# A change to a kernel

A Trainium2 kernel in raw Bass. Each change is traced through the code before it is run; then its result is given, and at the end why.

## The inputs

From the reference program:

~~~python
D_MODEL = 1024
BATCH = 1
SEQ = 1024
DEPTH = 2
DEC_BATCH = 8
DEC_SEQ = 8
PAST_LEN = 1024
PAGE_SIZE = 128
HEAD_DIM = 64
A_HEADS = 16
A_KV_HEADS = 4
A_GROUP = A_HEADS // A_KV_HEADS
A_WINDOW = 128
A_Q_W = A_HEADS * HEAD_DIM
A_KV_W = A_KV_HEADS * HEAD_DIM
A_QKV_WIDTH = A_Q_W + 2 * A_KV_W
B_SLOTS = 8
B_PATTERNS = ((128, 1), (512, 4), (2048, 16))
B_N_GROUPS = len(B_PATTERNS)
B_HEADS = B_N_GROUPS * B_SLOTS
B_MAX_WINDOW = max(w for w, _ in B_PATTERNS)
D_FF = -(-8 * D_MODEL // (3 * 256)) * 256
N_A_LAYERS = DEPTH // 2
N_B_LAYERS = DEPTH - N_A_LAYERS
BLOCK = 128
EPS = 1e-6
NEG = -1e30
kernel_name = 'yoco_swa_sink_dilated_decode_step'
_drawn_inputs = setup_inputs
def setup_inputs(seed: int = 0) -> dict:
    key = jax.random.key(seed)
    ks = jax.random.split(key, 18)
    wa = min(A_WINDOW, PAST_LEN)
    wb = min(B_MAX_WINDOW, PAST_LEN)
    def nrm(k, shape, scale=1.0):
        return scale * jax.random.normal(k, shape, jnp.float32)
    return {
        'x_prompt': nrm(ks[0], (BATCH, SEQ, D_MODEL)),
        'x_sample': nrm(ks[1], (DEC_BATCH, DEC_SEQ, D_MODEL)),
        'cache_a_k': nrm(ks[2], (N_A_LAYERS, DEC_BATCH, wa, A_KV_HEADS, HEAD_DIM)),
        'cache_a_v': nrm(ks[3], (N_A_LAYERS, DEC_BATCH, wa, A_KV_HEADS, HEAD_DIM)),
        'cache_b_k': nrm(ks[4], (DEC_BATCH, wb, B_SLOTS, HEAD_DIM)),
        'cache_b_v': nrm(ks[5], (DEC_BATCH, wb, B_SLOTS, HEAD_DIM)),
        'g_attn': 1.0 + nrm(ks[6], (DEPTH, D_MODEL), 0.05),
        'g_ffn': 1.0 + nrm(ks[7], (DEPTH, D_MODEL), 0.05),
        'w_qkv_a': nrm(ks[8], (N_A_LAYERS, D_MODEL, A_QKV_WIDTH), D_MODEL ** -0.5),
        'sinks_a': nrm(ks[9], (N_A_LAYERS, A_HEADS), 0.5),
        'w_o_a': nrm(ks[10], (N_A_LAYERS, A_Q_W, D_MODEL), A_Q_W ** -0.5),
        'g_kv': 1.0 + nrm(ks[11], (D_MODEL,), 0.05),
        'w_kv_s': nrm(ks[12], (D_MODEL, 2 * B_SLOTS * HEAD_DIM), D_MODEL ** -0.5),
        'w_q_b': nrm(ks[13], (N_B_LAYERS, D_MODEL, B_HEADS * HEAD_DIM), D_MODEL ** -0.5),
        'w_o_b': nrm(ks[14], (N_B_LAYERS, B_SLOTS * HEAD_DIM, D_MODEL), (B_SLOTS * HEAD_DIM) ** -0.5),
        'w_gate_up': nrm(ks[15], (DEPTH, D_MODEL, 2 * D_FF), D_MODEL ** -0.5),
        'w_down': nrm(ks[16], (DEPTH, D_FF, D_MODEL), D_FF ** -0.5),
        'g_final': 1.0 + nrm(ks[17], (D_MODEL,), 0.05),
    }
def setup_inputs(seed=0):
    import zlib
    import numpy as np
    out = dict(_drawn_inputs(seed))
    spreads = {}
    factors = {}
    for name, (base, spread) in spreads.items():
        noise = np.random.default_rng([zlib.crc32(name.encode()), seed]).standard_normal(out[name].shape)
        drawn = base * np.exp(spread * noise) if base else spread * noise
        out[name] = __import__('jax').numpy.asarray(drawn.astype(out[name].dtype))
    for name, factor in factors.items():
        out[name] = (out[name] * factor).astype(out[name].dtype)
    return out
~~~

## The kernel

This version passes the check below. Parts that the changes do not touch are left out, as marked.

~~~python
import numpy as np
import concourse.bass as bass
from concourse import mybir
from concourse.alu_op_type import AluOpType as ALU
F32 = mybir.dt.float32
F32R = mybir.dt.float32r
ACT = mybir.ActivationFunctionType
P = 128
DM = 1024
SEQ = 1024
NEWB, NEWT = 8, 8
NEW = NEWB * NEWT
TOK = SEQ + NEW
KT = DM // P
# ... lines 15 to 17 left out
PATTERNS = ((128, 1), (512, 4), (2048, 16))
NG = len(PATTERNS)
DFF = -(-8 * DM // (3 * 256)) * 256
FT = DFF // P
PAST = 1024
EPS = 1e-6
NEG = -1e30
SCALE = HD ** -0.5
UNSCALE = 1.0 / SCALE
CH = ((0, 384), (384, 384), (768, TOK - 768))
MT = -(-TOK // P)
# ... lines 29 to 34 stand in the diff
    out = [("kA", 2, KT), ("vA", 2, KT), ("qA", 8, KT), ("oA", 8, KT)]
    for l in range(2):
        if l == 1:
            out += [("kB", 4, KT), ("vB", 4, KT), ("qB", 12, KT), ("oB", 8, 4)]
        for c, n in enumerate(FCH):
            out += [(f"gu{l}{c}", 2 * n, KT), (f"dn{l}{c}", 8, n)]
    return out
class Plan:
    def __init__(self):
        self.first, self.groups, self.count, self.depth, self.order = {}, {}, {}, {}, []
        self.scaled = {}
# ... lines 46 to 53 left out
    def end(self, name):
        return self.first[name] + self.count[name]
    def next(self, name):
        at = self.order.index(name) + 1
# ... lines 58 to 60 left out
PLAN = Plan()
def program(nc, t):
    from contextlib import ExitStack
    ctx = ExitStack()
    with ctx:
        base = [16512]
        def at(name, shape, off, dt=F32):
            return nc.alloc_sbuf_tensor_at(name, shape, dt, offset=off)
        def take(nbytes):
            off = base[0]
# ... lines 71 to 73 left out
        XT = at("XT", [P, KT * TOK], take(KT * W4))
        o_xh, o_xl = take(KT * W4 + 256), take(KT * W4 + 256)
        XH = at("XH", [P, KT * TOK + 64], o_xh, F32R)
# ... lines 77 to 81 left out
        IDN = at("IDN", [P, P], take(512))
        ONES = at("ONES", [P, P], take(512))
        GAIN = at("GAIN", [P, 6 * KT], take(4 * 6 * KT))
# ... lines 85 to 90 left out
        SM = at("SM", [P, 96], take(384))
        R = base[0]
# ... lines 93 to 98 left out
        RB = at("RB", [P, TOK], R + 71680)
        SQS = at("SQS", [P, MT * P], R + 76032)
        YT = at("YT", [P, KT, TOK], R)
# ... lines 102 to 118 left out
        KB = at("KB", [P, 4 * SEQ], R + 49152)
        QNB = at("QNB", [P, 12, NEW], R + 65536)
        KNB = at("KNB", [P, 4, NEW], R + 68608)
        VNB = at("VNB", [P, 512], R + 69632)
        VST = at("VST", [P, MT, 512], R)
        VG = [at("VG0", [P, 8, 512], o_xh), at("VG1", [P, 8, 512], o_xh + 16384)]
        KP = [at("KP4", [P, 4 * SEQ], o_xl), at("KP16", [P, 4 * SEQ], o_xl + 16384)]
        TAB = [at("TAB1", [P, 8, 256], o_raw), at("TAB4", [P, 8, 256], R + 49152), at("TAB16", [P, 8, P], R + 57344)]
        UST = [at("UST0", [P, UROW], o_xh + 32768), at("UST1", [P, UROW], o_xl + 32768)]
        KC = at("KC", [P, 2, 4, KEPT], R)
# ... lines 129 to 135 stand in the diff
        OM = at("OM", [P, 512], o_xl + 21920)
        OS = at("OS", [P, P], o_xl + 34400)
        PNB = at("PNB", [P, KEPT + NEW], o_xl + 23968)
# ... lines 139 to 145 stand in the diff
            kc0 kc1 vc0 vc1 tsb sb_tab sb_stage sb_zero sb_s sb_ttr sb_exp sb_p sb_tr sb_evA sb_evD sb_pv sb_os sb_otr sb_oh sb_ol
            turn mg0 mg1 m_min m_d m_w m_sum m_c m_add m_om m_tr m_hi m_lo rows_out copies""".split()
        S = {n: ctx.enter_context(nc.semaphore("s_" + n)) for n in names}
        xin = [ctx.enter_context(nc.semaphore(f"s_xin{k}")) for k in range(KT)]
        block = ctx.enter_context(nc.Block())
        ds = bass.ds
        def bank_parts(j):
            return ((PS[:, 3 * j:3 * j + 2, 0:384], 0, 768), (PS[:, 3 * j + 2:3 * j + 3, 0:CH[2][1]], 768, CH[2][1]))
        def like(ap, j_cols):
            return ap.rearrange("p (c n) -> p c n", c=2 if j_cols == 768 else 1)
        def loop(eng, lo, hi, body):
            if hi - lo == 1:
                body(lo)
            elif hi > lo:
                with eng.Fori(lo, hi, 1) as i:
                    body(i)
        def groups_done(eng, name):
            for j in range(2):
                eng.wait_ge(S[f"free{j}"], PLAN.groups[name] + PLAN.count[name] // 2)
        def keys_of(b):
            w = t["bk_in"]
            w = w[b] if isinstance(b, int) else w[ds(b, 1)].rearrange("b f k -> (b f) k")
            return w.rearrange("(c p) k -> p c k", p=P)[:, :, 0:KEPT]
        def values_of(b):
            w = t["bv_in"]
            w = w[b] if isinstance(b, int) else w[ds(b, 1)].rearrange("b k d -> (b k) d")
            return w.rearrange("(c p) d -> p c d", p=P)[:, 0:6]
        def copies(sp, c):
            sp.dma_start(t["bkS"][c], t["bk_in"][c, :, NEWT:PAST]).then_inc(S["copies"], 16)
            sp.dma_start(t["bvS"][c], t["bv_in"][c, NEWT:PAST, :]).then_inc(S["copies"], 16)
# ... lines 176 to 182 stand in the diff
                    d = dst[b, h] if isinstance(b, int) else dst[ds(b, 1), h]
                    if g == 2:
                        for r in range(2):
                            dd = d[r] if isinstance(b, int) else d[:, r].rearrange("b i d -> (b i) d")
                            sp.dma_start(dd, UST[h][64 * r:64 * r + 64, :]).then_inc(S[f"ust{h}"], 16)
# ... lines 188 to 194 stand in the diff
                src = PS[:, 3 * j + c, 0:w].rearrange("p (i r) -> p r i", r=r)
                rb = RB[:, 384 * c:384 * c + w].rearrange("p (i r) -> p r i", r=r)
                nc.vector.tensor_tensor(q[:, :, 384 * c // r:(384 * c + w) // r], src, rb, ALU.mult)
            nc.vector.tensor_tensor(QNB[:, n, :], PS[:, 3 * j + 2, 256:320], RB[:, SEQ:TOK], ALU.mult).then_inc(S[f"free{j}"], 1)
# ... lines 199 to 204 left out
        def v_phase(eng, s, which, dst, is_act):
            for m in range(0 if is_act else 1, MT, 2):
                if m == MT - 1:
                    eng.wait_ge(S["slab"], s + 2)
                else:
                    eng.wait_ge(S["vps"], (MT - 1) * which + m + 1)
                if is_act:
                    nc.scalar.activation(dst(m), PS[:, m % 6, 0:256], ACT.Copy, scale=RST[:, m:m + 1]).then_inc(S["vev_act"], 1)
                else:
                    nc.vector.tensor_scalar(dst(m), PS[:, m % 6, 0:256], RST[:, m:m + 1], None, ALU.mult).then_inc(S["vev_dve"], 1)
        def raw_count(s, j):
            return (s - j) // 2 + 1 if isinstance(s, int) else (s - j + 2) // 2
        PLAN_S = [0, 4, 7, 11, 14]
        PLAN_H = [[1, 7, 13, 18], [23, 29, 35, 40]]
        @block.sync
        def _(sp):
            def slab(s, j, nk, src):
# ... lines 222 to 225 left out
            def slabs(name, w, skip=0):
                s0, n, nk = PLAN.first[name], PLAN.count[name], PLAN.depth[name]
                def pair(i):
                    for j in range(2):
                        src = w[2 * i + j] if isinstance(i, int) else w[ds(2 * i + j, 1)].rearrange("a p n -> (a p) n")
# ... lines 231 to 256 left out
            sp.wait_ge(S["wl"], PLAN.end("qB"))
            sp.dma_start(TAB[0][:], t["tabB1"]).then_inc(S["tab1"], 16)
            sp.wait_ge(S["slab"], PLAN.end("qB"))
# ... lines 260 to 265 left out
            store_u(sp, 0, t["u"][0].rearrange("(b h p) d -> b h p d", h=2, p=P), 0)
            sp.wait_ge(S["score"], 64 + 32)
            sp.wait_ge(S["kperm"], 8)
            sp.wait_ge(S["rows_out"], 80)
            sp.dma_start(TAB[1][:], t["tabB4"]).then_inc(S["tab4"], 16)
            sp.dma_start(TAB[2][:], t["tabB16"]).then_inc(S["tab16"], 16)
            sp.wait_ge(S["pv"], 64 + 32)
            v16 = vrow[0:SEQ].rearrange("(i n r) d -> r i n d", r=2, n=8)
# ... lines 274 to 300 stand in the diff
                copies(sp, 4 + c)
# ... lines 302 to 308 stand in the diff
            sp.wait_ge(S["rows_out"], 16 * 5)
        @block.gpsimd
        def _(pool):
            nc.gpsimd.memset(EPSB[:], EPS).then_inc(S["eps"], 1)
# ... lines 313 to 315 left out
            def scale(name, gain, lo=0, hi=None):
                s0, n = PLAN.first[name], PLAN.count[name]
                def pair(i):
                    for j in range(2):
# ... lines 320 to 323 left out
                        nc.gpsimd.tensor_tensor(w, w, g, ALU.mult).then_inc(S["scaled"], 1)
# ... lines 325 to 328 left out
            def stage(src, u):
# ... lines 330 to 369 left out
            def stage_b(g, i):
                for u in range(8):
                    pool.wait_ge(S["score"], 64 + 32 * g + 8 * i + u - 7)
                    stage(QB[:, ds((4 * g + u % 4) * SEQ + (2 * i + u // 4) * P, P)], u)
            def reorder(p, x):
                r = PATTERNS[1 + x][1]
                nc.gpsimd.tensor_copy(KP[x][:, ds(p * SEQ, SEQ)].rearrange("p (r i) -> p r i", r=r),
                                      KB[:, ds(p * SEQ, SEQ)].rearrange("p (i r) -> p r i", r=r)).then_inc(S["kperm"], 1)
            def stage_keys(i, first=False):
                for u in range(8):
                    if not first:
                        pool.wait_ge(S["score"], 64 + 8 * i + u - 7)
                    stage(QB[:, ds((u % 4) * SEQ + (2 * i + u // 4) * P, P)], u)
                    if u % 4 == 3:
                        x = u // 4
                        pool.wait_ge(S["stage"], 64 + 8 * i + u + 1)
                        reorder(i, x)
                        pool.wait_ge(S["kperm"], 2 * i + x + 1)
            pool.wait_ge(S["slab"], PLAN.end("qB"))
            stage_keys(0, True)
# ... lines 390 to 396 stand in the diff
            def sample(b, first, merged=None):
                if not first:
                    pool.wait_ge(S["sb_s"], b)
                if merged is not None:
                    pool.wait_ge(S["m_om"], merged)
                for kk in range(2):
                    src = QNB[64 * kk:64 * kk + 64, :, ds(b * NEWT, NEWT)]
                    dst = SQN[64 * kk:64 * kk + 64, :, :, 8 * kk:8 * kk + 8].rearrange("p g a n -> p (g a) n")
                    nc.gpsimd.tensor_copy(dst, src).then_inc(S["sb_stage"], 1)
            def merge(b, j, staged):
# ... lines 407 to 409 left out
                for g in range(NG):
                    u = MG[j][:, g, 0:512].rearrange("p (h d) -> p h d", h=8)
                    nc.gpsimd.tensor_tensor(u, u, c[:, 8 * g:8 * g + 8, :], ALU.mult).then_inc(S["m_add"], 1)
                pool.wait_ge(S["m_add"], 4 * b + 3)
                nc.gpsimd.tensor_tensor(MG[j][:, 0, 0:512], MG[j][:, 0, 0:512], MG[j][:, 1, 0:512], ALU.add).then_inc(S["m_add"], 1)
                pool.wait_ge(S["m_add"], 4 * b + 4)
                if not (isinstance(b, int) and b == 0):
                    pool.wait_ge(S["m_tr"], b)
                nc.gpsimd.tensor_tensor(OM[:], MG[j][:, 0, 0:512], MG[j][:, 2, 0:512], ALU.add).then_inc(S["m_om"], 1)
# ... lines 419 to 423 left out
            def pair(i):
                sample(2 * i + 1, False, 2 * i)
                merge(2 * i, 0, 2 * i + 2)
                sample(2 * i + 2, False, 2 * i + 1)
                merge(2 * i + 1, 1, 2 * i + 3)
            loop(pool, 1, 3, pair)
            sample(7, False, 6)
            merge(6, 0, 8)
# ... lines 432 to 437 stand in the diff
                s, nk = PLAN.first[name] + x, PLAN.depth[name]
                if not (isinstance(s, int) and s < 2):
                    act.wait_ge(S["slab"], s - 1)
                if name[:2] in ("oA", "oB", "dn"):
                    act.wait_ge(S[f"raw{j}"], 16 * raw_count(s, j))
                else:
                    act.wait_ge(S["scaled"], PLAN.scaled[name] + x + 1)
                nc.scalar.copy(WH[:, j, 0:nk * P], RAW[:, j, 0:nk * P]).then_inc(S["wh"], 1)
            def t_phase(name, evac, prefetch=True):
                s0, n = PLAN.first[name], PLAN.count[name]
                def pair(i, last=False):
                    for j in range(2):
                        if not last:
                            split_hi(name, 2 * i + j + 2, j)
                        elif prefetch and PLAN.next(name):
                            split_hi(PLAN.next(name), j, j)
                        if evac:
                            evac(i, j, s0 + 2 * i + j)
                loop(act, 0, n // 2 - 1, pair)
                pair(n // 2 - 1, True)
# ... lines 458 to 460 left out
            def squares(norm, k, j):
                q = KT * norm + k
                if not (isinstance(k, int) and q < 2):
                    act.wait_ge(S["sqs"], q - 1)
                nc.scalar.activation(SQ[:, j, :], XT[:, ds(k * TOK, TOK)], ACT.Square).then_inc(S["sq"], 1)
            def high(k):
# ... lines 467 to 478 stand in the diff
                    nc.scalar.activation(RB[:, a:a + w], PS[:, 6 + c % 2, 0:w], ACT.Sqrt, bias=EPSB[:],
                                         scale=1.0 / DM).then_inc(S["std"], 1)
                if columns:
                    act.wait_ge(S["sums"], PLAN_S[norm] + 4)
                    nc.scalar.activation(STD[:], PS[:, 7, 0:MT], ACT.Sqrt, bias=EPSB[:], scale=1.0 / DM).then_inc(S["std"], 1)
            start("kA")
            for k in range(KT):
                act.wait_ge(xin[k], 16)
                high(k)
                squares(0, k, k % 2)
            act.wait_ge(S["eps"], 1)
            roots(0, True)
            t_phase("kA", None)
            act.wait_ge(S["rb"], 4)
# ... lines 493 to 495 left out
            def attention(units0, n_bodies, peel, widths, finish):
                def exp_unit(i, u, w):
                    U = units0 + 8 * i + u
                    act.wait_ge(S["ttr"], U + 1)
# ... lines 500 to 510 left out
                def body(i, prev, cur=True, first=False, prev_first=False):
# ... lines 512 to 526 left out
            def finish_a(i, prev, st, cur):
# ... lines 528 to 530 left out
                def hi(b, h):
                    act.wait_ge(S["otr"], 2 * b + h + 1)
                    dst = XH[:, 0:KT * TOK].rearrange("p (k n) -> p k n", k=KT)[:, 4 * h:4 * h + 4, ds(b * P, P)]
# ... lines 534 to 552 left out
            for a in range(2):
                act.wait_ge(S["sa_pv"], a + 1)
                for kk in range(2):
                    src = PS[64 * kk:64 * kk + 64, 6 + a, :].rearrange("p (b k g i) -> p k g b i", b=8, k=2, g=4)[:, kk]
                    dst = XH[64 * kk:64 * kk + 64, 0:KT * TOK].rearrange("p (k n) -> p k n", k=KT)[:, 4 * a:4 * a + 4, SEQ:TOK]
# ... lines 558 to 607 left out
            def sample(b, j):
                act.wait_ge(S["sb_ttr"], 4 * b + 4)
                nc.scalar.activation(PSB[:, j, :], PSB[:, j, :], ACT.Exp, bias=SM[:, 3:4], scale=-1.0,
                                     accum_out=SM[:, 8:9]).then_inc(S["sb_exp"], 1)
# ... lines 612 to 614 left out
            def sample_keys(b):
                act.wait_ge(S["sb_tr"], 2 * b + 1)
                if not (isinstance(b, int) and b == 0):
                    act.wait_ge(S["sb_pv"], b)
                nc.scalar.copy(PTS[:, 0:4, :], PS[:, 5, :].rearrange("p (c n) -> p c n", c=4)).then_inc(S["sb_evA"], 1)
            def sample_out(b):
                act.wait_ge(S["sb_pv"], b + 1)
                if not (isinstance(b, int) and b == 0):
# ... lines 623 to 625 left out
                for kk in range(2):
                    src = PS[64 * kk:64 * kk + 64, 2, 0:P].rearrange("p (a n) -> p a n", a=4)[:, :, 8 * kk:8 * kk + 8]
                    dst = XH[64 * kk:64 * kk + 64, 0:4 * TOK].rearrange("p (k n) -> p k n", k=4)[:, :, ds(SEQ + b * NEWT, NEWT)]
                    nc.scalar.copy(dst, src).then_inc(S["sb_oh"], 1)
            def merge_out(b):
# ... lines 631 to 659 stand in the diff
                dve.wait_ge(S["wh"], s + 1)
                nc.vector.tensor_tensor(WL[:, j, 0:nk * P], RAW[:, j, 0:nk * P], WH[:, j, 0:nk * P].bitcast(F32),
                                        ALU.subtract).then_inc(S["wl"], 1)
            def t_phase(name, evac, prefetch=True, peel=False):
                s0, n, nk = PLAN.first[name], PLAN.count[name], PLAN.depth[name]
                def pair(i, last=False):
                    for j in range(2):
                        s = s0 + 2 * i + j
                        if not last:
                            split_lo(s + 2, j, nk)
                        elif prefetch and PLAN.next_depth(name):
                            split_lo(s + 2, j, PLAN.next_depth(name))
                        if evac:
                            evac(i, j, s)
                if peel:
                    pair(0)
                loop(dve, int(peel), n // 2 - 1, pair)
                pair(n // 2 - 1, True)
# ... lines 678 to 680 left out
            def low(x, k, j=None):
                dve.wait_ge(S["xh"], KT * x + k + 1)
                nc.vector.tensor_tensor(XL[:, ds(k * TOK, TOK)], XT[:, ds(k * TOK, TOK)],
                                        XH[:, ds(k * TOK, TOK)].bitcast(F32), ALU.subtract).then_inc(S["xn"], 1)
            def add_squares(norm, k, j):
                dve.wait_ge(S["sq"], KT * norm + k + 1)
                if isinstance(k, int) and k == 0:
                    if norm:
                        dve.wait_ge(S["sums"], PLAN_S[norm])
                    nc.vector.tensor_copy(SQS[:, 0:TOK], SQ[:, 0, :]).then_inc(S["sqs"], 1)
                else:
                    dve.wait_ge(S["sqs"], KT * norm + k)
                    nc.vector.tensor_tensor(SQS[:, 0:TOK], SQS[:, 0:TOK], SQ[:, j, :], ALU.add).then_inc(S["sqs"], 1)
# ... lines 694 to 708 left out
            def times_rms(dst, j, off, w):
                c = off // 384
                ps = PS[:, 3 * j:3 * j + 2, 0:384] if w == 768 else PS[:, 3 * j + c:3 * j + c + 1, off - 384 * c:off - 384 * c + w]
# ... lines 712 to 729 left out
            def attention(units0, n_bodies, peel, widths, table, loaded, init, norm, extra):
                def scores(i, u, w):
# ... lines 732 to 739 left out
                    for kk in range(2):
                        h = 2 * u + kk
                        ins = nc.vector.tensor_tensor_reduce(
                            out=SB[:, u % 4, kk, 0:w], in0=PS[:, u % 2, kk * w:(kk + 1) * w], in1=table(u, kk, w),
                            scale=-SCALE, scalar=init(h), op0=ALU.add, op1=ALU.min, accum_out=SM[:, h:h + 1])
# ... lines 745 to 751 left out
                def body(i, prev, cur=True, first=False, prev_first=False):
# ... lines 753 to 771 left out
            def norm_a(b, h):
                dve.wait_ge(S["esink"], 2 * b + h + 1)
                lo = 8 * h
# ... lines 775 to 785 left out
            def extra_a(i, prev, st, cur):
                def dsink(b, h):
                    lo = 8 * h
# ... lines 789 to 791 left out
                def lo_part(b, h):
                    dve.wait_ge(S["ohi"], 2 * b + h + 1)
                    xl = XL[:, 0:KT * TOK].rearrange("p (k n) -> p k n", k=KT)[:, 4 * h:4 * h + 4, ds(b * P, P)]
                    xh = XH[:, 0:KT * TOK].rearrange("p (k n) -> p k n", k=KT)[:, 4 * h:4 * h + 4, ds(b * P, P)]
# ... lines 796 to 818 left out
            for b in range(NEWB):
# ... lines 820 to 825 left out
                nc.vector.tensor_tensor_reduce(out=PSA[:, b, P:192], in0=PS[:, b % 2, P:192], in1=TSA[:, w0:w0 + 64],
                                               scale=-SCALE, scalar=SM[:, 8 + b:9 + b], op0=ALU.add, op1=ALU.min,
                                               accum_out=SM[:, b:b + 1]).then_inc(S["sa_ttr"], 1)
            dve.wait_ge(S["sa_es"], 1)
            nc.vector.tensor_tensor(SM[:, 40:48], SM[:, 16:24], SM[:, 32:40], ALU.add).then_inc(S["sa_p"], 1)
# ... lines 831 to 833 left out
            nc.vector.tensor_tensor(PSA[:], PSA[:], SM[:, 48:56].unsqueeze(2).to_broadcast([P, NEWB, 192]),
                                    ALU.mult).then_inc(S["sa_p"], 1)
# ... lines 836 to 838 left out
            for a in range(2):
                for kk in range(2):
                    dve.wait_ge(S["sa_out"], 2 * a + kk + 1)
                    src = PS[64 * kk:64 * kk + 64, 6 + a, :].rearrange("p (b k g i) -> p k g b i", b=8, k=2, g=4)[:, kk]
# ... lines 843 to 871 stand in the diff
                for c, nf in enumerate(FCH):
                    h0, fill0 = PLAN_H[l][c], PLAN.groups[f"gu{l}{c}"]
                    def evac_gu(i, j, s, h0=h0, fill0=fill0):
                        dve.wait_ge(S["slab"], s + 1)
                        if j == 0:
# ... lines 877 to 879 left out
                            dve.wait_ge(S["silu"], h0 + i)
                            nc.vector.tensor_tensor(GT[:], GT[:], RB[:], ALU.mult).then_inc(S["gt"], 1)
                            return
                        dve.wait_ge(S["gt"], h0 + i)
                        dve.wait_ge(S["hx"], h0 + i)
# ... lines 885 to 887 left out
                        dve.wait_ge(S["hh"], h0 + i)
                        nc.vector.tensor_tensor(HL[:, ds(i * TOK, TOK)], HT[:], HH[:, ds(i * TOK, TOK)].bitcast(F32),
                                                ALU.subtract).then_inc(S["hx"], 1)
# ... lines 891 to 898 left out
            dve.sem_inc(S["hx"], 1)
# ... lines 900 to 934 left out
            def sample(b, j):
                nc.vector.tensor_copy(TSN[:], TSW[:, :, ds(56 - 8 * b, NEW)]).then_inc(S["sb_tab"], 1)
                dve.wait_ge(S["sb_tab"], b + 1)
                dve.wait_ge(S["sb_s"], b + 1)
                segs = ((3, 0, R16, TSB[:, 0:512], 0), (4, 0, R4, TSB[:, 512:1024], 512), (1, 0, R1, TSB[:, 1024:1152], 1024))
                dve.sem_inc(S["turn"], 1)
                n = 0
                for bank, c0, w, tab, off in segs:
                    nc.vector.tensor_tensor_reduce(out=PSB[:, j, off:off + w], in0=PS[:, bank, c0:c0 + w], in1=tab,
                                                   scale=-SCALE, scalar=1e38 if n == 0 else SM[:, n - 1:n], op0=ALU.add,
                                                   op1=ALU.min, accum_out=SM[:, n:n + 1]).then_inc(S["sb_ttr"], 1)
                    n += 1
                    dve.wait_ge(S["sb_ttr"], 4 * b + n)
                    dve.sem_inc(S["turn"], 1)
                nc.vector.tensor_tensor_reduce(out=PSB[:, j, 1152:SCOLS].rearrange("p (g n) -> p g n", g=NG),
                                               in0=PS[:, 1, P:P + NG * NEW].rearrange("p (g n) -> p g n", g=NG),
                                               in1=TSN[:], scale=-SCALE, scalar=SM[:, 2:3],
                                               op0=ALU.add, op1=ALU.min, accum_out=SM[:, 3:4]).then_inc(S["sb_ttr"], 1)
# ... lines 953 to 977 left out
            def sums(b, j):
# ... lines 979 to 987 left out
                nc.vector.tensor_tensor(r1, r1, q[:, 1024:1152].rearrange("p (c n) -> p c n", c=2), ALU.add).then_inc(S["sb_p"], 1)
                nc.vector.tensor_tensor(q[:, 1152:1216], q[:, 1152:1216], q[:, 1280:1344], ALU.add).then_inc(S["sb_p"], 1)
# ... lines 990 to 993 left out
                nc.vector.tensor_scalar(PNB[:, 768:832], q[:, 1152:1216], rl, None, ALU.mult).then_inc(S["sb_p"], 1)
            def sample_keys(b):
                dve.wait_ge(S["sb_tr"], 2 * b + 2)
                if not (isinstance(b, int) and b == 0):
                    dve.wait_ge(S["sb_pv"], b)
                nc.vector.tensor_copy(PTS[:, 4:6, :], PS[:, 6, 0:256].rearrange("p (c n) -> p c n", c=2)).then_inc(S["sb_evD"], 1)
                nc.vector.tensor_copy(PTS[0:64, 6, :], PS[0:64, 6, 256:384]).then_inc(S["sb_evD"], 1)
            def sample_out(b):
                for kk in range(2):
                    dve.wait_ge(S["sb_oh"], 2 * b + kk + 1)
                    src = PS[64 * kk:64 * kk + 64, 2, 0:P].rearrange("p (a n) -> p a n", a=4)[:, :, 8 * kk:8 * kk + 8]
                    hi, lo = (XH[64 * kk:64 * kk + 64, z * TOK:(z + 4) * TOK].rearrange("p (k n) -> p k n", k=4)[:, :, ds(SEQ + b * NEWT, NEWT)]
                              for z in (0, 4))
                    nc.vector.tensor_tensor(lo, src, hi.bitcast(F32), ALU.subtract).then_inc(S["sb_ol"], 1)
            def merge_out(b):
                dve.wait_ge(S["m_hi"], b + 1)
# ... lines 1010 to 1040 stand in the diff
        def _(pe):
            mm = nc.tensor.matmul
            def tiles(x, first=0):
                return lambda k, a, n: x[:, (k + first) * TOK + a:(k + first) * TOK + a + n]
            def slab(s, j, nk, hi, lo, fill, operand):
                pe.wait_ge(S["wl"], s + 1)
                if not (isinstance(fill, int) and fill == 0):
                    pe.wait_ge(S[f"free{j}"], fill)
# ... lines 1049 to 1055 left out
                ins.then_inc(S["slab"], 1)
            def t_phase(name, hi, lo, operand, norm=None, columns=False):
                s0, n, nk, g0 = PLAN.first[name], PLAN.count[name], PLAN.depth[name], PLAN.groups[name]
                def pair(i):
                    for j in range(2):
                        slab(s0 + 2 * i + j, j, nk, hi, lo, g0 + i, operand)
                        if norm is not None and isinstance(i, int) and i + j == 0:
                            sums(norm, columns)
                if norm is not None:
                    pair(0)
                loop(pe, 0 if norm is None else 1, n // 2, pair)
            def sums(norm, columns=False):
# ... lines 1068 to 1107 left out
            def attention(units0, n_bodies, peel, widths, keys, values, finish):
# ... lines 1109 to 1137 left out
                def body(i, prev, cur=True, first=False, prev_first=False):
# ... lines 1139 to 1217 left out
                    t_phase(f"dn{l}{c}", tiles(HH), tiles(HL), lambda k: pe.wait_ge(S["hx"], h0 + k + 1))
# ... lines 1219 to 1225 left out
            def keys_b(g):
                src = KB if g == 0 else KP[g - 1]
                def keys(i, u, w, first):
                    p, h = u % 4, u // 4
                    if g == 0:
                        off = 0 if first and h == 0 else (2 * i - 1 + h) * P
                    elif g == 1:
                        off = 2 * i * P
                    else:
                        off = (2 * i + h) * P
# ... lines 1236 to 1254 left out
            def sample_scores(b, j):
                pe.wait_ge(S["sb_stage"], 2 * b + 2)
                pe.wait_ge(S[f"kc{j}"], 16 * raw_count(b, j))
                if not (isinstance(b, int) and b == 0):
                    pe.wait_ge(S["sb_ttr"], 4 * b)
                for p in range(4):
                    o = slice(32 * p, 32 * p + 32)
                    mm(PS[o, 3, 0:512], SQN[:, 2, p, :], KC[:, j, p, 0:512], start=True, stop=True)
                    mm(PS[o, 4, 0:512], SQN[:, 1, p, :], KC[:, j, p, 256:768], start=True, stop=True)
                    k1 = KC[:, j, p, 256:768].rearrange("p (c n) -> p c n", c=2)[:, :, 192:256]
                    mm(PS[o, 1, 0:P].rearrange("p (c n) -> p c n", c=2), SQN[:, 0, p, :], k1, start=True, stop=True)
                    for g in range(NG):
# ... lines 1267 to 1273 stand in the diff
                    pe.wait_ge(S["sb_evD"], 2 * b)
                for c in range(4):
                    ins = nc.tensor.transpose(PS[:, 5, c * P:(c + 1) * P], PNB[:, c * P:(c + 1) * P], IDN[:])
                ins.then_inc(S["sb_tr"], 1)
                for c in range(2):
                    nc.tensor.transpose(PS[:, 6, c * P:(c + 1) * P], PNB[:, (4 + c) * P:(5 + c) * P], IDN[:])
                nc.tensor.transpose(PS[0:NEW, 6, 256:384], PNB[:, KEPT:KEPT + NEW], IDN[:]).then_inc(S["sb_tr"], 1)
                pe.wait_ge(S["sb_evA"], b + 1)
                pe.wait_ge(S["sb_evD"], 2 * b + 2)
                pe.wait_ge(S[f"vc{j}"], 16 * raw_count(b, j))
                if not (isinstance(b, int) and b == 0):
                    pe.wait_ge(S["sb_os"], b)
                for c in range(7):
                    for p in range(4):
                        o = PS[32 * p:32 * p + 32, 7, 0:P]
                        f = slice(p * P, (p + 1) * P)
                        if c < 6:
                            mm(o, PTS[:, c, 32 * p:32 * p + 32], VC[:, j, c, f], start=(c == 0), stop=False)
# ... lines 1292 to 1303 stand in the diff
                nc.tensor.transpose(PS[:, 2, 0:P], OS[:], IDN[:]).then_inc(S["sb_otr"], 1)
            pe.wait_ge(S["onorm0"], 8 + 12)
# ... lines 1306 to 1319 stand in the diff
            ffn(1)
            sums(4)
def slopes(n):
    return np.asarray(2.0 ** (-8.0 * (np.arange(n) + 1) / n), dtype=np.float32)
# ... lines 1324 to 1326 left out
def key_order():
    k = np.arange(PAST)
    low, near = k % 16 < 8, k >= PAST // 2
# ... lines 1330 to 1434 left out
~~~

## The check

Each version is built for the chip and then run in the instruction-level simulator with its race detector on. The run must end, and the outputs must be finite and agree with the reference within bounds. A version can fail by a data race, a semaphore race, a deadlock, NaN or inf, wrong values, a read of memory that it has not written, or a refusal by the build. The simulator fills memory that was never written with NaN and refuses most reads of bytes that still belong to an earlier tile.

## Change 1, to the kernel above

~~~diff
--- before.py
+++ after.py
@@ -29,6 +29,7 @@
 FCH = (6, 6, 5, 5)
 UROW = B_SLOTS * HD + 2 * B_SLOTS
 KEPT = 768
+YPOOL = 2
 R16, R4, R1 = 512, 512, 128
 SCOLS = R16 + R4 + R1 + NG * NEW
 def phases():
@@ -129,7 +130,7 @@
         VC = at("VC", [P, 2, 6, 512], R + 24576)
         SQN = at("SQN", [P, NG, 4, 32], o_xl)
         TSB = at("TSB", [P, R16 + R4 + R1], o_xl + 1536)
-        TSN = at("TSN", [P, NG, NEW], o_xl + 33632)
+        TSN = at("TSN", [P, NG, NEW], R + 79872)
         TSW = at("TSW", [P, NG, 120], o_xl + 6144)
         PSB = at("PSB", [P, 2, SCOLS], o_xl + 7584)
         PTS = at("PTS", [P, 7, P], o_xl + 18336)
@@ -139,7 +140,7 @@
         MG = [at("MG0", [P, NG, UROW], o_xl + 27296), at("MG1", [P, NG, UROW], R + 49152)]
         PS = ctx.enter_context(nc.psum_tensor("PS", [P, 8, 512], F32))
         names = """raw0 raw1 wh wl slab free0 free1 vps vev_act vev_dve const ones gain pad
-            sq sqs sums std rb eps xh xn silu gt yt yout scaled hh hx
+            sq sqs sums std rb eps xh xn silu gt yg yp yt yout scaled hh hx
             stage clear score ttr exp tr pev0 pev1 pv dsink esink rl onorm0 onorm1 otr ohi olo
             tabA nsink tab1 tab4 tab16 kperm vnew vst_out vg0 vg1 ust0 ust1
             cA tsa sa_q sa_s sa_ttr sa_exp sa_es sa_p sa_tr sa_evA sa_evD sa_pv sa_out sa_outlo
@@ -176,7 +177,7 @@
             if c == 0:
                 sp.dma_start(t["akS"], t["ak_in"][:, :, NEWT:P]).then_inc(S["copies"], 16)
                 sp.dma_start(t["avS"], t["av_in"][:, NEWT:P, :]).then_inc(S["copies"], 16)
-        def store_u(sp, body0, dst, g):
+        def store_u(sp, body0, dst, g, lo=0, hi=4):
             def body(b):
                 for h in range(2):
                     sp.wait_ge(S[f"onorm{h}"], 8 + body0 + b + 1)
@@ -188,7 +189,7 @@
                     else:
                         dd = d if isinstance(b, int) else d.rearrange("b p d -> (b p) d")
                         sp.dma_start(dd, UST[h][:]).then_inc(S[f"ust{h}"], 16)
-            loop(sp, 0, 4, body)
+            loop(sp, lo, hi, body)
         def store_q(n, j, r):
             q = QB[:, n * SEQ:(n + 1) * SEQ].rearrange("p (r i) -> p r i", r=r)
             for c, w in ((0, 384), (1, 384), (2, 256)):
@@ -274,27 +275,36 @@
             for r in range(2):
                 sp.dma_start(VG[0][64 * r:64 * r + 64, :, :], v16[r]).then_inc(S["vg0"], 16)
             store_u(sp, 4, t["u"][1].rearrange("(h p b) d -> b h p d", h=2, b=4), 1)
-            store_u(sp, 8, t["u"][2].rearrange("(i b h r) d -> b h r i d", r=2, h=2, b=4), 2)
-            sp.wait_ge(S["stage"], 64 + 96)
-            sp.wait_ge(S["score"], 64 + 96)
+            sp.wait_ge(S["stage"], 64 + 64)
+            sp.wait_ge(S["score"], 64 + 64)
+            for j in range(2):
+                sp.dma_start(KC[:, j], keys_of(j)).then_inc(S[f"kc{j}"], 16)
             sp.dma_start(TSB[:], t["tabSB"]).then_inc(S["tsb"], 16)
             sp.dma_start(TSW[:], t["tabSW"]).then_inc(S["tsb"], 16)
+            u2 = t["u"][2].rearrange("(i b h r) d -> b h r i d", r=2, h=2, b=4)
+            store_u(sp, 8, u2, 2, 0, 3)
+            sp.wait_ge(S["stage"], 64 + 96)
+            for j in range(2):
+                sp.dma_start(VC[:, j], values_of(j)).then_inc(S[f"vc{j}"], 16)
+            store_u(sp, 8, u2, 2, 3, 4)
+            sp.wait_ge(S["score"], 64 + 96)
+            sp.wait_ge(S["ttr"], 64 + 96)
             sp.wait_ge(S["ust0"], 16 * 16)
             sp.wait_ge(S["ust1"], 16 * 16)
+            def merge_load(b, j):
+                src = t["u"][:, ds(b * P, P), :].rearrange("g p d -> p g d")
+                sp.dma_start(MG[j][:], src).then_inc(S[f"mg{j}"], 16)
+            merge_load(0, 0)
+            merge_load(1, 1)
             def sample_loads(i):
                 for j in range(2):
                     b = 2 * i + j
-                    if not (isinstance(i, int) and i == 0):
-                        sp.wait_ge(S["sb_s"], 2 * i + j - 1)
+                    sp.wait_ge(S["sb_s"], b - 1)
                     sp.dma_start(KC[:, j], keys_of(b)).then_inc(S[f"kc{j}"], 16)
-                    if not (isinstance(i, int) and i == 0):
-                        sp.wait_ge(S["sb_pv"], 2 * i + j - 1)
+                    sp.wait_ge(S["sb_pv"], b - 1)
                     sp.dma_start(VC[:, j], values_of(b)).then_inc(S[f"vc{j}"], 16)
-                    if not (isinstance(i, int) and i == 0):
-                        sp.wait_ge(S["m_om"], 2 * i + j - 1)
-                    src = t["u"][:, ds(b * P, P), :].rearrange("g p d -> p g d")
-                    sp.dma_start(MG[j][:], src).then_inc(S[f"mg{j}"], 16)
-            sample_loads(0)
+                    sp.wait_ge(S["m_om"], b - 1)
+                    merge_load(b, j)
             loop(sp, 1, 4, sample_loads)
             slabs("oB", t["w_oB"])
             for c in range(len(FCH)):
@@ -302,7 +312,14 @@
                 slabs(f"gu1{c}", t[f"w_gu1{c}"])
                 slabs(f"dn1{c}", t[f"w_dn1{c}"])
             for k in range(KT):
-                sp.wait_ge(S["yt"], k + 1)
+                if k < 2 * YPOOL:
+                    k = k // 2 if k % 2 == 0 else KT - YPOOL + k // 2
+                else:
+                    k -= YPOOL
+                if k < KT - YPOOL:
+                    sp.wait_ge(S["yt"], k + 1)
+                else:
+                    sp.wait_ge(S["yp"], k - (KT - YPOOL) + 1)
                 sp.dma_start(t["yT"][k], YT[:, k, :]).then_inc(S["yout"], 16)
             sp.wait_ge(S["yout"], 16 * KT)
             sp.wait_ge(S["copies"], 16 * 18)
@@ -390,7 +407,6 @@
             loop(pool, 1, 4, stage_keys)
             for g in range(1, NG):
                 loop(pool, 0, 4, lambda i: stage_b(g, i))
-            pool.wait_ge(S["score"], 64 + 96)
             pool.wait_ge(S["stage"], 64 + 96)
             nc.gpsimd.memset(SQN[:], 0.0).then_inc(S["sb_zero"], 1)
             pool.wait_ge(S["sb_zero"], 1)
@@ -432,6 +448,10 @@
             merge(7, 1, 8)
             for c in range(len(FCH)):
                 scale(f"gu1{c}", 4)
+            pool.wait_ge(S["rb"], PLAN_S[4] + 3)
+            for n, k in enumerate(range(KT - YPOOL, KT)):
+                pool.wait_ge(S["yg"], n + 1)
+                nc.gpsimd.tensor_tensor(YT[:, k, :], YT[:, k, :], RB[:], ALU.mult).then_inc(S["yp"], 1)
         @block.scalar
         def _(act):
             def split_hi(name, x, j):
@@ -467,12 +487,11 @@
                 nc.scalar.copy(XH[:, ds(k * TOK, TOK)], XT[:, ds(k * TOK, TOK)]).then_inc(S["xh"], 1)
             def after_o(norm, name):
                 act.wait_ge(S["slab"], PLAN.end(name))
-                high(0)
-                high(1)
+                for k in range(KT - 1):
+                    high(k)
                 act.wait_ge(S["free1"], PLAN.groups[name] + KT // 2)
+                high(KT - 1)
                 squares(norm, KT - 1, 1)
-                for k in range(2, KT):
-                    high(k)
             def roots(norm, columns=False):
                 for c, (a, w) in enumerate(CH):
                     act.wait_ge(S["sums"], PLAN_S[norm] + c + 1)
@@ -631,29 +650,36 @@
                 act.wait_ge(S["m_tr"], b + 1)
                 dst = XH[:, 0:4 * TOK].rearrange("p (k n) -> p k n", k=4)[:, :, ds(b * P, P)]
                 nc.scalar.copy(dst, PS[:, 0, :].rearrange("p (k n) -> p k n", k=4)).then_inc(S["m_hi"], 1)
-            def batch(b, j, first=False, last=False):
-                if not first:
+            def batch(b, j):
+                if not (isinstance(b, int) and b == 0):
                     sample_keys(b - 1)
-                if not last:
+                if not (isinstance(b, int) and b == NEWB):
+                    sample(b, j)
                     merge_w(b, j)
-                    sample(b, j)
-                if not first:
+                if not (isinstance(b, int) and b == 0):
                     sample_out(b - 1)
-                    merge_out(b - 1)
-            batch(0, 0, first=True)
+                if not (isinstance(b, int) and b < 2):
+                    merge_out(b - 2)
+            batch(0, 0)
             batch(1, 1)
             def pair(i):
                 batch(2 * i, 0)
                 batch(2 * i + 1, 1)
             loop(act, 1, 4, pair)
-            batch(8, 0, last=True)
+            batch(8, 0)
+            merge_out(7)
             act.wait_ge(S["rows_out"], 80)
             start("oB")
             t_phase("oB", evac_sq(3, "oB"))
             after_o(3, "oB")
             roots(3)
             ffn(1)
-            roots(4)
+            act.wait_ge(S["slab"], PLAN.end("dn13"))
+            for k in range(KT - YPOOL, KT):
+                g = GAIN[:, 5 * KT + k:5 * KT + k + 1]
+                nc.scalar.activation(YT[:, k, :], XT[:, k * TOK:(k + 1) * TOK], ACT.Copy, scale=g).then_inc(S["yg"], 1)
+                if k == KT - YPOOL:
+                    roots(4)
         @block.vector
         def _(dve):
             def split_lo(s, j, nk):
@@ -843,29 +869,36 @@
                     xh, xl = (X[64 * kk:64 * kk + 64, 0:KT * TOK].rearrange("p (k n) -> p k n", k=KT)[:, 4 * a:4 * a + 4, SEQ:TOK]
                               .rearrange("p g (b i) -> p g b i", b=8) for X in (XH, XL))
                     nc.vector.tensor_tensor(xl, src, xh.bitcast(F32), ALU.subtract).then_inc(S["sa_outlo"], 1)
-            def evac_res(norm=None, split=False):
+            def add_residual(n, j, s):
+                dve.wait_ge(S["slab"], s + 1)
+                for ps, off, w in bank_parts(j):
+                    x = like(XT[:, ds(n * TOK + off, w)], w)
+                    ins = nc.vector.tensor_tensor(x, x, ps, ALU.add)
+                ins.then_inc(S[f"free{j}"], 1)
+            def evac_res(norm=None, split=False, late=False):
                 def evac(i, j, s):
-                    dve.wait_ge(S["slab"], s + 1)
                     n = 2 * i + j
-                    for ps, off, w in bank_parts(j):
-                        x = like(XT[:, ds(n * TOK + off, w)], w)
-                        ins = nc.vector.tensor_tensor(x, x, ps, ALU.add)
-                    ins.then_inc(S[f"free{j}"], 1)
+                    if late and isinstance(n, int) and n == KT - 1:
+                        return
+                    add_residual(n, j, s)
                     if norm is not None and not (isinstance(n, int) and n == 0):
                         add_squares(norm, n - 1, 1 - j)
                         if split:
                             low(norm, n - 1)
                 return evac
-            def after_o(norm):
-                low(norm, 0)
-                low(norm, 1)
+            def after_o(norm, name):
+                dve.wait_ge(S["slab"], PLAN.end(name))
+                for k in range(KT - 3):
+                    low(norm, k)
+                add_residual(KT - 1, 1, PLAN.end(name) - 1)
+                for k in range(KT - 3, KT):
+                    low(norm, k)
+                add_squares(norm, KT - 2, 0)
                 add_squares(norm, KT - 1, 1)
-                for k in range(2, KT):
-                    low(norm, k)
             dve.wait_ge(S["pv"], 64)
             start("oA")
-            t_phase("oA", evac_res(1), peel=True)
-            after_o(1)
+            t_phase("oA", evac_res(1, late=True), peel=True)
+            after_o(1, "oA")
             rstd(1)
             dve.wait_ge(S["rows_out"], 48)
             def ffn(l):
@@ -1010,31 +1043,33 @@
                 hi, lo = (XH[:, z * TOK:(z + 4) * TOK].rearrange("p (k n) -> p k n", k=4)[:, :, ds(b * P, P)] for z in (0, 4))
                 nc.vector.tensor_tensor(lo, PS[:, 0, :].rearrange("p (k n) -> p k n", k=4), hi.bitcast(F32),
                                         ALU.subtract).then_inc(S["m_lo"], 1)
-            def batch(b, j, first=False, last=False):
-                if not first:
+            def batch(b, j):
+                if not (isinstance(b, int) and b == 0):
                     sample_keys(b - 1)
-                if not last:
+                if not (isinstance(b, int) and b == NEWB):
+                    sample(b, j)
                     weights(b, j)
-                    sample(b, j)
                     sums(b, j)
-                if not first:
+                if not (isinstance(b, int) and b == 0):
                     sample_out(b - 1)
-                    merge_out(b - 1)
-            batch(0, 0, first=True)
+                if not (isinstance(b, int) and b < 2):
+                    merge_out(b - 2)
+            batch(0, 0)
             batch(1, 1)
             def pair(i):
                 batch(2 * i, 0)
                 batch(2 * i + 1, 1)
             loop(dve, 1, 4, pair)
-            batch(8, 0, last=True)
+            batch(8, 0)
+            merge_out(7)
             start("oB")
             dve.wait_ge(S["rows_out"], 80)
-            t_phase("oB", evac_res(3), peel=True)
-            after_o(3)
+            t_phase("oB", evac_res(3, late=True), peel=True)
+            after_o(3, "oB")
             rstd(3)
             ffn(1)
             rstd(4)
-            for k in range(KT):
+            for k in range(KT - YPOOL):
                 nc.vector.scalar_tensor_tensor(YT[:, k, :], XT[:, k * TOK:(k + 1) * TOK],
                                                GAIN[:, 5 * KT + k:5 * KT + k + 1], RB[:], ALU.mult, ALU.mult).then_inc(S["yt"], 1)
         @block.tensor
@@ -1267,7 +1302,14 @@
                         c0 = P + g * NEW
                         ins = mm(PS[o, 1, c0:c0 + NEW], SQN[:, g, p, :], KNB[:, p, :], start=True, stop=True)
                 ins.then_inc(S["sb_s"], 1)
-            def sample_values(b, j):
+            def merged(b):
+                pe.wait_ge(S["m_om"], b + 1)
+                if not (isinstance(b, int) and b == 0):
+                    pe.wait_ge(S["m_lo"], b)
+                for c in range(4):
+                    ins = nc.tensor.transpose(PS[:, 0, c * P:(c + 1) * P], OM[:, c * P:(c + 1) * P], IDN[:])
+                ins.then_inc(S["m_tr"], 1)
+            def sample_values(b, j, first=False):
                 pe.wait_ge(S["sb_p"], 6 * b + 6)
                 if not (isinstance(b, int) and b == 0):
                     pe.wait_ge(S["sb_evA"], b)
@@ -1292,12 +1334,8 @@
                         else:
                             ins = mm(o, PTS[0:NEW, 6, 32 * p:32 * p + 32], VNB[0:NEW, f], start=False, stop=True)
                 ins.then_inc(S["sb_pv"], 1)
-                pe.wait_ge(S["m_om"], b + 1)
-                if not (isinstance(b, int) and b == 0):
-                    pe.wait_ge(S["m_lo"], b)
-                for c in range(4):
-                    ins = nc.tensor.transpose(PS[:, 0, c * P:(c + 1) * P], OM[:, c * P:(c + 1) * P], IDN[:])
-                ins.then_inc(S["m_tr"], 1)
+                if not first:
+                    merged(b - 1)
                 pe.wait_ge(S["sb_os"], b + 1)
                 if not (isinstance(b, int) and b == 0):
                     pe.wait_ge(S["sb_ol"], 2 * b)
@@ -1306,14 +1344,19 @@
             pe.wait_ge(S["onorm1"], 8 + 12)
             sample_scores(0, 0)
             sample_scores(1, 1)
-            sample_values(0, 0)
+            sample_values(0, 0, True)
+            sample_scores(2, 0)
+            sample_values(1, 1)
             def pair(i):
-                sample_scores(2 * i, 0)
-                sample_values(2 * i - 1, 1)
                 sample_scores(2 * i + 1, 1)
                 sample_values(2 * i, 0)
-            loop(pe, 1, 4, pair)
+                sample_scores(2 * i + 2, 0)
+                sample_values(2 * i + 1, 1)
+            loop(pe, 1, 3, pair)
+            sample_scores(7, 1)
+            sample_values(6, 0)
             sample_values(7, 1)
+            merged(7)
             pe.wait_ge(S["sb_ol"], 16)
             pe.wait_ge(S["m_lo"], 8)
             t_phase("oB", tiles(XH), tiles(XH, 4), None)
~~~

### Trace

1. The hunks in order.
- `YPOOL = 2` is new. `TSN` moves from `o_xl + 33632` to `R + 79872`. Semaphores `yg`, `yp` are added.
- `store_u` gains `lo, hi`. SP loads `KC`, `TSB`, `TSW`, `VC` earlier, around group 2's stores, and splits out `merge_load`.
- SP's `yT` stores are reordered and wait on `yt` or `yp`.
- Pool loses `score >= 160` before the `SQN` memset and gains two multiplies on `YT`.
- ACT: `after_o` reordered, `batch` reordered with `merge_out(b - 2)`, `YT[6..7]` pre-scaled.
- DVE: `add_residual`, late residual 7, `after_o`, `batch`, six `YT` rows instead of eight.
- PE: `merged(b - 1)` inside `sample_values(b)`.

2. Space for `TSN`: 3 * 64 * 4 = 768 bytes, R+79872..80640. `SQS` is 9 * 128 * 4 = 4608 bytes at R+76032, ending at 80640, so `TSN` is its columns 960..1151. Could a norm read overwritten pad? Norms 3 and 4 call `roots` and `sums` without columns, and `tensor_copy(SQS[:, 0:TOK], ...)` rewrites 0..1087 first, on the DVE that reads `TSN`. The 64 pad columns matter only to column sums, whose last use is norm 2. `RB` ends at 76032. Tiles at lines 102 to 118 are left out.

3. Early `KC`: R..R+24576. Query staging reads `(4 * g + u % 4) * SEQ`, so one group is 16384 bytes. If `QB` starts at R (its line is left out), `KC` covers group 0 and half of group 1. Each staged unit adds one to `stage`: group 0 reaches 96, group 1 reaches 128. `sp.wait_ge(S["stage"], 64 + 64)` covers both. `VC` (R+24576..49152) needs group 2 staged, and it follows `stage >= 160`.

4. Early `TSB`, `TSW`: o_xl+1536..7584, inside `KP4` (o_xl..16384), which group 1's scores read. `score >= 128` ends group 1; group 2 reads `KP16` from 16384. For `SQN` at o_xl..1536, the removed wait is replaced by the last `stage_b`: 64 + 64 + 24 + 7 - 7 = 152 >= 128. `KP4` is free.

5. Does SP block group 2? It stores bodies 0..2, then waits `stage` 160, which needs score 152, then stores body 3. Staging needs no store of body 3. `loop(sp, 3, 4)` calls `body(3)` with an int, and `d[r]` has shape (64, 528), matching the `UST` half. `ust0` totals 4 + 4 + 8 = 16 DMAs, matching 16*16. `merge_load` follows all of them. `MG0` (27296..33632) touches `KP16` and `UST1`, closed by score 160 and `ust1`; `MG1` over `TAB4` is closed by `ttr` 160.

6. `OS` at o_xl+34400 still lies on `UST1` (ends 34880). Its writer comes after `sb_pv` in `sample_out(0)`, in batch 1, after `merge_w(0)`. That merge works on `MG0`, loaded after the `ust1` wait; the writer's exact lines are left out. `TSN`, now written before `weights`, no longer lies there. `PSB` over `KP16` waits for `sb_s`, issued after all attention matmuls.

7. PE order: scores 0, 1, values 0, scores 2, values 1; then i=1: scores 3, values 2, scores 4, values 3; i=2: 5, 4, 6, 5; tail: scores 7, values 6, 7, merged 7. Every index occurs once. Scores 2 waits `sb_ttr` 8, which is DVE sample 1, needing `sb_s` 2 and `sb_tr` 2: both earlier. Banks 1, 3, 4 are thus read before rewriting. Bank 0 in `merged(b)` waits `m_lo` b; bank 2 waits `sb_ol` 2b; bank 7 waits `sb_os` b.

8. Is there a cycle through the delayed merge? Pool `merge(b)` waits `m_tr` b, raised by `merged(b - 1)` in values b, before that routine's last `sb_os` wait. `merged(b - 1)` needs `m_om` b, from merge b-1, and `m_lo` b-1, from `merge_out(b - 2)` in batch b.
For b=2, values 2 needs `m_lo` 1: `merge_out(0)` in batch 2, after `sample_out(1)`, fed by values 1. But batch 2's ACT also needs `sample_keys(1)`, sample 2 and `merge_w(2)` first; sample 2 uses scores 2, already done. `merge_out(0)` itself needs `m_tr` 1, from values 1. No cycle on the printed waits.
Pool sample 3 needs `m_om` 2, so `m_tr` 1, before scores 3. Last: `merged(6)` needs `m_lo` 6, from batch 7; `merge_out(6)` follows in batch 8; `merged(7)` needs `m_lo` 7; then `merge_out(7)`. It drains.

9. SP refills: b=2 waits `sb_s` 1, `sb_pv` 1, `m_om` 1; b=3 waits 2, 2, 2. `m_om` 2 needs `m_tr` 1 from values 1, whose scores 2 use `kc0` = 32, already issued. Middle b=4 waits 3, 3, 3, with `m_tr` 2 from values 2, whose `vc0` = 32 was loaded at b=2. Fine.

10. Does later `merge_out` lose protection for merge weights that Pool reads? Previously batch b-1 ended on `m_hi` b-1, so `m_om` b-1 before `weights(b)`. Now `sample(b)` comes first and waits `sb_s` b+1; scores b needs Pool's sample b, which in the printed loop waits `m_om` b-1. The same bound is recovered.

11. `after_o`. Late evacuation returns only for int n = 7, from the final `pair(3, True)`. Squares 0..5 are added in the phase, so `sqs` = 8*norm + 6, meeting ACT's need for squares 7 (q - 1). DVE runs low 0..4, residual 7, low 5..7, squares 6 and 7. ACT runs high 0..6 before `free1`, then high 7: no cycle. ACT's overwrite of `XH` and DVE's of `XL` follow `slab` end. `high(6)` needs residual 6, which squares 6 in the unprinted `evac_sq` must already consume.

12. Tail. ACT writes `YT[6..7]`, R+26112..34816, after `slab` end of `dn13`, so PE has finished operands there. `XT[7]` must be final: norm 4's square 7 must occur in `ffn(1)`, since `roots` followed it directly before; that line is left out. Copy with a `[P, 1]` scale matches `v_phase`. Pool operates only on SBUF, as the Trainium skill's PSUM page requires (GpSimd cannot touch PSUM). It waits `yg` n+1 and `rb` 14 + 3 = 17, all three chunks. SP order is 0, 6, 1, 7, 2, 3, 4, 5: all eight stored, with `yp` 1, 2 and `yt` 1..6.

13. The riskiest new access is `KC` written under running group 2; `stage >= 128` closes it. The delayed merge chain is next, and its semaphore counts close. Remaining risk sits in omitted layout and wait lines. The forecast is a pass.

Verdict before the run: it passes the check (chance of passing: 84 in 100).

### Result

The version passed the check.

## Why change 1 passed

A near version failed with a data race:

~~~text
RaceCondition: Single-core race (core 0)
WRITE(TSN_108) without proper synchronization with prior op WRITE(UST1_103) which is DVE instruction #1407, but this WRITE is only synchronized with DVE instructions through #1404.
Prior Instruction I-5714 : DVE TensorCopy out=[dt.float32@UST1_103_set:[[528, 128], [1, 512]]] in=[dt.float32@PS_set+2560:[[4096, 128], [1, 512]]]  update:S[s_onorm1]++1
Current Instruction I-5716 : DVE TensorCopy wait:S[s_tsb]>=32 out=[dt.float32@TSN_108_set:[[192, 128], [1, 192]]] in=[dt.float32@TSW_109_set+56:[[360, 128], [120, 3], [1, 64]]]  update:S[s_sb_tab]++1
  Fil
~~~

From that version to this one:

~~~diff
--- before.py
+++ after.py
@@ -131,5 +131,5 @@
         SQN = at("SQN", [P, NG, 4, 32], o_xl)
         TSB = at("TSB", [P, R16 + R4 + R1], o_xl + 1536)
-        TSN = at("TSN", [P, NG, NEW], o_xl + 33632)
+        TSN = at("TSN", [P, NG, NEW], R + 79872)
         TSW = at("TSW", [P, NG, 120], o_xl + 6144)
         PSB = at("PSB", [P, 2, SCOLS], o_xl + 7584)
~~~

The easiest place to break is the table `TSN`. `UST1` is 528 × 4 = 2112 bytes from o_xl+32768, ending at o_xl+34880. The old `TSN`, 768 bytes from o_xl+33632 to o_xl+34400, lies inside it.

Before the change, SP issued the `tsb` loads only after the whole `store_u` of group 2, whose last body waits `onorm1` for 20, and DVE ran `weights(b, j)` before `sample`. Change 1 moves the `TSB` and `TSW` loads ahead of those stores and puts `sample(b, j)` first. The wait `tsb >= 32` then no longer covers the last `UST1` writes.

The near version keeps the old address. Its message names the pair: a DVE copy into `UST1` that increments `s_onorm1` (#1407), and the `TSN` copy waiting only `s_tsb >= 32`, ordered through #1404. The store DMA reading `UST1` would be exposed as well (not run alone).

The line `TSN = at("TSN", [P, NG, NEW], R + 79872)` removes the overlap. The new bytes are the last 768 of `SQS`, which ends at R+80640.

The deciding rule comes from the code and the message: when a wait, a load whose semaphore it waits for, or the write behind it is moved, some wait or explicit drain ahead of an engine's next write to SBUF must still order every earlier access to the bytes that this write takes.

The trace in hindsight. The forecast was right. Step 6 decided it: "`TSN`, now written before `weights`, no longer lies there" is the fact on which the near version fails; step 2 checked the new home, columns 960..1151 of `SQS`. Step 13 ranked `KC` as riskiest, a choice of emphasis.

Steps 2, 3, 6, 11 and 12 leaned on left-out lines: the tiles at the same offsets, the start of `QB`, the writer of `OS`, the body of `evac_sq`, and square 7 in `ffn(1)`. The pass settles that those lines produce no reported fault in the simulator; it settles nothing about the chip.

To carry over. When a load whose semaphore releases a later write is issued earlier, or a consumer is reordered, compare the byte range of that write with every staging buffer whose last writes and stores the old order had covered.
